# A change to a kernel

A Trainium2 kernel in Tile. Each change is traced through the code before it is run; then its result is given, and at the end why.

## The inputs

From the reference program:

~~~python
D_MODEL = 2048
BATCH = 1
SEQ = 256
DEPTH = 1
N_META = 16
EPS = 1e-6
HEAD_DIM = 64
N_Q_HEADS = 16
N_KV_HEADS = 2
GROUP = N_Q_HEADS // N_KV_HEADS
WINDOW = 128
BLOCK = 128
Q_DIM = N_Q_HEADS * HEAD_DIM
KV_DIM = N_KV_HEADS * HEAD_DIM
LRU_WIDTH = 1024
LRU_BLOCKS = 16
LRU_BW = LRU_WIDTH // LRU_BLOCKS
CONV_W = 4
LRU_C = 8.0
IN_DIM = Q_DIM + 2 * KV_DIM + 2 * LRU_WIDTH
MIX_DIM = Q_DIM + LRU_WIDTH
PEER_HEADS = 8
N_KEYS = 128
N_EXPERTS = N_KEYS * N_KEYS
PEER_TOPK = 16
PEER_DK = 256
PEER_DK_HALF = PEER_DK // 2
PEER_CHUNK = 128
kernel_name = "hymba_swa_rglru_peer_block"
_drawn_inputs = setup_inputs
def setup_inputs(seed: int = 0) -> dict:
    key = jax.random.key(seed)
    ks = jax.random.split(key, 24)
    f32 = jnp.float32
    def nrm(k, shape, scale):
        return jax.random.normal(k, shape, f32) * scale
    def gain(k, shape):
        return 1.0 + 0.02 * jax.random.normal(k, shape, f32)
    u_a = jax.random.uniform(ks[10], (DEPTH, LRU_WIDTH), f32, 0.9, 0.999)
    sig_l = u_a ** (1.0 / LRU_C)
    lru_lambda = jnp.log(sig_l) - jnp.log1p(-sig_l)
    return {
        "x": jax.random.normal(ks[0], (BATCH, SEQ, D_MODEL), f32),
        "meta_tokens": nrm(ks[1], (N_META, D_MODEL), 1.0),
        "norm_mix_g": gain(ks[2], (DEPTH, D_MODEL)),
        "w_in": nrm(ks[3], (DEPTH, D_MODEL, IN_DIM), D_MODEL ** -0.5),
        "b_in": nrm(ks[4], (DEPTH, IN_DIM), 0.02),
        "sinks": nrm(ks[5], (DEPTH, N_Q_HEADS), 0.5),
        "conv_w": nrm(ks[6], (DEPTH, CONV_W, LRU_WIDTH), CONV_W ** -0.5),
        "conv_b": nrm(ks[7], (DEPTH, LRU_WIDTH), 0.02),
        "w_r": nrm(ks[8], (DEPTH, LRU_BLOCKS, LRU_BW, LRU_BW), LRU_BW ** -0.5),
        "b_r": nrm(ks[9], (DEPTH, LRU_BLOCKS, LRU_BW), 0.02),
        "w_i": nrm(ks[11], (DEPTH, LRU_BLOCKS, LRU_BW, LRU_BW), LRU_BW ** -0.5),
        "b_i": nrm(ks[12], (DEPTH, LRU_BLOCKS, LRU_BW), 0.02),
        "lru_lambda": lru_lambda,
        "gn_attn_g": gain(ks[13], (DEPTH, Q_DIM)),
        "gn_lru_g": gain(ks[14], (DEPTH, LRU_WIDTH)),
        "w_out": nrm(ks[15], (DEPTH, MIX_DIM, D_MODEL), MIX_DIM ** -0.5),
        "norm_ffn_g": gain(ks[16], (DEPTH, D_MODEL)),
        "peer_wq": nrm(ks[17], (DEPTH, D_MODEL, PEER_HEADS * PEER_DK), D_MODEL ** -0.5),
        "peer_sub_keys": nrm(ks[18], (DEPTH, PEER_HEADS, 2, N_KEYS, PEER_DK_HALF), PEER_DK_HALF ** -0.5),
        "peer_u": nrm(ks[19], (DEPTH, N_EXPERTS, D_MODEL), D_MODEL ** -0.5),
        "peer_v": nrm(ks[20], (DEPTH, N_EXPERTS, D_MODEL), 0.5),
        "final_norm_g": gain(ks[21], (D_MODEL,)),
    }
def setup_inputs(seed=0):
    import zlib
    import numpy as np
    out = dict(_drawn_inputs(seed))
    spreads = {}
    factors = {'sinks': 7.096, 'b_r': 5.897, 'b_i': 4.55, 'final_norm_g': 2.764}
    for name, (base, spread) in spreads.items():
        noise = np.random.default_rng([zlib.crc32(name.encode()), seed]).standard_normal(out[name].shape)
        drawn = base * np.exp(spread * noise) if base else spread * noise
        out[name] = __import__('jax').numpy.asarray(drawn.astype(out[name].dtype))
    for name, factor in factors.items():
        out[name] = (out[name] * factor).astype(out[name].dtype)
    return out
~~~

## The kernel

This version passes the check below. Parts that the changes do not touch are left out, as marked.

~~~python
from contextlib import ExitStack
import concourse.bass as bass
import concourse.tile as tile
from concourse import mybir
from concourse.masks import make_identity
from concourse._compat import with_exitstack
F32 = mybir.dt.float32
F32R = mybir.dt.float32r
I32 = mybir.dt.int32
U32 = mybir.dt.uint32
AF = mybir.ActivationFunctionType
ALU = mybir.AluOpType
AX = mybir.AxisListType
PSUM = bass.MemoryType.PSUM
DRAM = bass.MemoryType.DRAM
D = 2048
KD = 16
NM = 16
S = 256
T = NM + S
EPS = 1e-6
NEG = -1e30
LOW = -3.0e38
NKEY = 128
NH = 8
TOPK = 16
G1, G2, CW, CB, BR, BI, LAM, GNR, GNA, BIN = 0, 16, 32, 64, 72, 80, 88, 96, 104, 112
NPAR = 138
XB, KB_, VB, QB, GB = 0, 8, 9, 10, 18
NBS = [16, 8, 5, 4, 3, 2, 2, 2]
OFFS = [0, 16, 24, 29, 33, 36, 38, 40]
NCAND = 50
# ... lines 33 to 39 stand in the diff
    V, SC, PE, GP = nc.vector, nc.scalar, nc.tensor, nc.gpsimd
    cst = ctx.enter_context(tc.tile_pool(name="cst", bufs=1))
    st = ctx.enter_context(tc.tile_pool(name="st", bufs=4))
    dr = ctx.enter_context(tc.tile_pool(name="dr", bufs=1, space=DRAM))
    h2_d = dr.tile([128, KD, S], F32, name="h2_d")
# ... lines 45 to 51 stand in the diff
    epsc = cst.tile([128, 1], F32, name="epsc")
    c8 = cst.tile([128, 8], F32, name="c8")
    rs2c = cst.tile([128, 2], F32, name="rs2c")
    sinks = cst.tile([128, 16], F32, name="sinks")
    def pcol(base, i):
        return par[:, base + i:base + i + 1]
    def bcast(ap, shape):
# ... lines 59 to 64 stand in the diff
    def at(slot, fn):
        later.setdefault(slot, []).append(fn)
    def load(src):
        raw = st.tile([128, 1024], F32, tag="raw", name="raw", bufs=3)
        nc.sync.dma_start(raw, src)
        return raw
    def split(raw):
        out = []
# ... lines 73 to 81 stand in the diff
        for k in range(8):
            hi, lo = parts[k // 4]
            c = slice(128 * (k % 4), 128 * (k % 4) + 128)
            PE.matmul(acc, hi[:, c], xh[:, k0 + k, :], start=first and k == 0, stop=False)
            PE.matmul(acc, hi[:, c], xl[:, k0 + k, :], start=False, stop=False)
            PE.matmul(acc, lo[:, c], xh[:, k0 + k, :], start=False, stop=last and k == 7)
    def acc_tile():
        return ps.tile([128, 512], F32, tag="acc", name="acc", bufs=4)
# ... lines 90 to 104 stand in the diff
        p = aux_tile()
        PE.matmul(p[:, :n], ones, ssq, start=True, stop=True)
        sd = pool.tile([128, T], F32, tag="sd", name="sd", bufs=1)
        SC.activation(sd[:, :n], p[:, :n], AF.Sqrt, bias=epsc, scale=1.0 / width)
        V.reciprocal(dst, sd[:, :n])
    f2x, f1x, f0x = ExitStack(), ExitStack(), ExitStack()
    f2 = f2x.enter_context(tc.tile_pool(name="f2", bufs=1))
    f1 = f1x.enter_context(tc.tile_pool(name="f1", bufs=1))
    f0 = f0x.enter_context(tc.tile_pool(name="f0", bufs=1))
    hT = f2.tile([128, KD, T], F32, tag="t3", name="hT")
    xgh = f0.tile([128, KD, T], F32R, name="xgh")
    xgl = f0.tile([128, KD, T], F32R, name="xgl")
    rstd1 = f0.tile([128, T], F32, name="rstd1")
    rstd2 = f2.tile([128, S], F32, name="rstd2")
    ss2 = f2.tile([128, S], F32, name="ss2")
    ssA = f1.tile([128, S], F32, name="ssA")
    ssL = f1.tile([128, S], F32, name="ssL")
    rsA = f1.tile([128, S], F32, name="rsA")
    rsL = f1.tile([128, S], F32, name="rsL")
    masks = f1.tile([128, T], F32, name="masks")
    mask0 = f1.tile([128, NM + 128], F32, name="mask0")
    bd = f1.tile([128, 2, 8, 128], F32, tag="mah", name="bd")
    kT = f1.tile([128, T], F32, name="kT")
    vT = f1.tile([128, T], F32, name="vT")
    vz = f1.tile([128, 3, 2, 128], F32, name="vz")
    xp = f1.tile([128, 2, T + 3], F32, name="xp")
    mLh = f1.tile([128, 8, S], F32R, name="mLh")
    mLl = f1.tile([128, 8, S], F32R, name="mLl")
    mAl = f1.tile([128, 8, S], F32R, name="mAl")
    t1 = f2.tile([128, 2, 8, T], F32, tag="t1", name="lru1")
# ... lines 135 to 146 stand in the diff
        nc.sync.dma_start(hT[:, 12:16, :], hT_d[:, 12:16, :])
    def xg(k):
        SC.activation(xgh[:, k, :], hT[:, k, :], AF.Copy, scale=pcol(G1, k))
# ... lines 150 to 156 stand in the diff
        GP.memset(xp, 0.0)
        GP.memset(bd, 0.0)
        for i, wd in enumerate((wr_d, wi_d)):
            for e in range(2):
                GP.dma_start(bd[64 * e:64 * e + 64, i, :, 64 * e:64 * e + 64],
                             wd[:, e].rearrange("b c d -> c b d"))
        GP.memset(vz, 0.0)
        GP.memset(masks, 0.0)
        GP.affine_select(out=masks[:, NM:NM + 128], in_=masks[:, NM:NM + 128], pattern=[[1, 128]],
                         compare_op=ALU.is_ge, fill=NEG, base=-1, channel_multiplier=-1)
        GP.affine_select(out=masks[:, NM + 128:], in_=masks[:, NM + 128:], pattern=[[-1, 128]],
# ... lines 168 to 184 stand in the diff
        V.scalar_tensor_tensor(sp[1], lam, -1.0, lam, ALU.mult, ALU.max)
        SC.activation(sp[1], sp[1], AF.Exp, scale=-1.0)
        V.tensor_scalar(sp[2], sp[1], 2.0, None, ALU.add)
        V.reciprocal(sp[2], sp[2])
        V.tensor_tensor(sp[1], sp[1], sp[2], ALU.mult)
        V.tensor_tensor(sp[2], sp[1], sp[1], ALU.mult)
        V.tensor_scalar(sp[3], sp[2], 1.0 / 17, 1.0 / 15, ALU.mult, ALU.add)
        for d in (13, 11, 9, 7, 5, 3, 1):
            V.tensor_tensor(sp[3], sp[3], sp[2], ALU.mult)
            V.tensor_scalar(sp[3], sp[3], 1.0 / d, None, ALU.add)
        V.tensor_tensor(sp[3], sp[3], sp[1], ALU.mult)
        V.scalar_tensor_tensor(sp[3], sp[3], 2.0, sp[0], ALU.mult, ALU.add)
        V.tensor_scalar(c8, sp[3], -8.0, None, ALU.mult)
# ... lines 198 to 227 stand in the diff
    CH = [(0, NM), (NM, 128), (NM + 128, 128)]
    def v_rows():
        for c, (o, n) in enumerate(CH):
            p = aux_tile()
            PE.transpose(p[:n, :128], vT[:, o:o + n], ident)
            for e in range(2):
# ... lines 234 to 238 left out
    def q_post(j):
        def post(acc):
            qTs[j] = f1.tile([128, S], F32, tag="q", name="q", bufs=3)
            evict(acc, QB + j, NM, qTs[j])
        return post
    def scores(j, tb):
        nk = NM + 128 * (tb + 1)
        mk = masks if tb else mask0
        q = qTs[j]
        s = f1.tile([128, 2, T + 1], F32, tag="s", name="s", bufs=3)
        nm = f1.tile([128, 4], F32, tag="nm", name="nm", bufs=3)
        for e in range(2):
            p = aux_tile()
            PE.matmul(p[:, :nk], q[64 * e:64 * e + 64, tb * 128:tb * 128 + 128],
                      kT[64 * e:64 * e + 64, :nk], start=True, stop=True)
# ... lines 254 to 261 stand in the diff
        sTs[j, tb] = s
    def turn(j, tb):
        s = sTs.pop((j, tb))
        out = []
        for e in range(2):
            p = aux_tile()
            for c, (o, n) in enumerate(CH[:tb + 2]):
                PE.transpose(p[:n, c * 128:c * 128 + 128], s[:, e, o:o + n], ident)
            pT = f1.tile([128, 3, 128], F32, tag="pT", name="pT", bufs=4)
            V.tensor_copy(pT[:NM, 0, :], p[:NM, 0:128])
            SC.activation(pT[:, 1:tb + 2, :], p[:, 128:128 * (tb + 2)].rearrange("p (c t) -> p c t", t=128), AF.Copy)
            out.append(pT)
        pTs[j, tb] = out
    def weigh(j, tb):
        pT = pTs.pop((j, tb))
        po = aux_tile()
        for e in range(2):
            for c, (o, n) in enumerate(CH[:tb + 2]):
                PE.matmul(po[:, :128], vz[:n, c, e, :], pT[e][:n, c, :], start=(e == 0 and c == 0), stop=(e == 1 and c == tb + 1))
        if tb == 0:
            oTs[j] = f1.tile([128, S], F32, tag="o", name="o", bufs=2)
        V.tensor_copy(oTs[j][:, tb * 128:tb * 128 + 128], po[:, :128])
# ... lines 284 to 290 stand in the diff
            SC.activation(sq, o, AF.Square)
            GP.tensor_tensor(ss, ss, sq, ALU.add)
        SC.activation(mh[:, j, :], o, AF.Copy, scale=pcol(gb, j))
# ... lines 294 to 329 stand in the diff
            if n == 0:
                f0x.close()
                box["f3x"] = ExitStack()
# ... lines 333 to 355 stand in the diff
            if n == 0:
                SC.activation(ss2, h2T[:, n, :], AF.Square)
            else:
                sq = box["f3"].tile([128, S], F32, tag="sq2", name="sq2")
                SC.activation(sq, h2T[:, n, :], AF.Square)
                GP.tensor_tensor(ss2, ss2, sq, ALU.add)
            if n % 4 == 3:
                GP.dma_start(h2_d[:, n - 3:n + 1, :], h2T[:, n - 3:n + 1, :])
# ... lines 364 to 370 stand in the diff
    for n in range(NLEAD, KD):
        add(wout_d[n, 1], out_first(n))
        add(wout_d[n, 0], out_second(n))
    def open_wq():
        box["f3x"].close()
        f1x.close()
        xx = box["xx"] = ExitStack()
        xpool = box["xpool"] = xx.enter_context(tc.tile_pool(name="xpool", bufs=1, side="right"))
# ... lines 379 to 385 stand in the diff
        box["top"] = rp.tile([128, 2, 16, 16], F32, name="top")
        box["tix"] = rp.tile([128, 2, 16, 16], U32, name="tix")
        box["f4x"] = ExitStack()
        f4 = box["f4"] = box["f4x"].enter_context(tc.tile_pool(name="f4", bufs=2))
        box["sk"] = f4.tile([128, 16, NKEY], F32, name="skT", bufs=1)
        GP.dma_start(box["sk"], sk_d)
    def norm2():
        rstd_row(ss2, S, D, rstd2, box["f4"])
        p = aux_tile()
        for tb in range(2):
            PE.matmul(p[:, tb:tb + 1], ss2[:, tb * 128:tb * 128 + 128], ones[:, 0:1], start=True, stop=True)
        SC.activation(rs2c, p[:, 0:2], AF.Sqrt, bias=epsc, scale=1.0 / D)
        V.reciprocal(rs2c, rs2c)
    def xnorm(k):
        tm = box["f4"].tile([128, S], F32, tag="xn", name="xn")
        xh, xl = box["x"]
        V.scalar_tensor_tensor(tm, box["h2T"][:, k, :], pcol(G2, k), rstd2, ALU.mult, ALU.mult)
        SC.activation(xh[:, k, :], tm, AF.Copy)
        V.tensor_tensor(xl[:, k, :], tm, xh[:, k, :].bitcast(F32), ALU.subtract)
    def top_scores(tb, hp):
        s = box["s"][:, tb, hp, :]
        for r in range(2):
            m = box["top"][:, tb, hp, 8 * r:8 * r + 8]
            V.max(out=m, in_=s)
            V.max_index(out=box["tix"][:, tb, hp, 8 * r:8 * r + 8], in_max=m, in_values=s)
            if r == 0:
                V.match_replace(out=s, in_to_replace=m, in_values=s, imm_value=LOW)
    def key_scores(hp):
        q = box.pop(("q", hp))
        p = aux_tile()
        for tb in range(2):
            PE.matmul(p[:, tb * 128:tb * 128 + 128], q[:, tb * 128:tb * 128 + 128], box["sk"][:, hp, :], start=True, stop=True)
        SC.activation(box["s"][:, :, hp, :], p[:, :256].rearrange("p (b k) -> p b k", k=128), AF.Copy)
        for tb in range(2):
            box["tops"].append((tb, hp))
    def wq_post(hp):
        def post(acc):
            q = box["f4"].tile([128, S], F32, tag="q", name="q")
            SC.activation(q, acc, AF.Copy)
            box["q", hp] = q
        return post
# ... lines 427 to 433 stand in the diff
    at(wq0, norm2)
    for hp in range(16):
        s_ = add_block(wq_d[hp], xr_src, S, wq_post(hp))
# ... lines 437 to 450 stand in the diff
        ecan = rp.tile([128, NH, NCAND], F32, name="ecan")
        best = rp.tile([128, NH, 16], F32, name="best")
        pos = rp.tile([128, NH, 16], U32, name="pos")
        posf = rp.tile([128, NH, 16], F32, name="posf")
        es = rp.tile([128, NH, 16], F32, name="es")
# ... lines 456 to 459 left out
        for tb in range(2):
            V.tensor_copy(ixf, tix[:, tb])
            xv = ixf.rearrange("p (h q) k -> p h q k", q=2)[:, :, 0, :]
            V.tensor_scalar(xv, xv, 128.0, None, ALU.mult)
            yield 400
            for src, dst in ((top[:, tb], cand), (ixf, ecan)):
                sv = src.rearrange("p (h q) k -> p h q k", q=2)
                a_, b_ = sv[:, :, 0, :], sv[:, :, 1, :]
                for a in range(8):
                    nb = NBS[a]
                    V.tensor_tensor(dst[:, :, OFFS[a]:OFFS[a] + nb], b_[:, :, 0:nb],
                                    bcast(a_[:, :, a:a + 1], [128, NH, nb]), ALU.add)
                V.tensor_tensor(dst[:, :, 42:50], a_[:, :, 8:16], bcast(b_[:, :, 0:1], [128, NH, 8]), ALU.add)
# ... lines 473 to 483 left out
            for h in range(NH):
# ... lines 485 to 487 left out
                V.tensor_tensor(eq, eq, bcast(ecan[:, h, None, :], [128, 16, NCAND]), ALU.mult)
                yield 900
                V.tensor_reduce(out=es[:, h, :], in_=eq, axis=AX.X, op=ALU.add)
                yield 900
            V.tensor_copy(zs, best[:, :, 0])
            V.tensor_tensor(best, best, bcast(zs[:, :, None], [128, NH, 16]), ALU.subtract)
            SC.activation(best, best, AF.Exp, scale=rs2c[:, tb:tb + 1])
# ... lines 495 to 500 left out
            V.tensor_reduce(out=zs, in_=best, axis=AX.X, op=ALU.add)
            V.reciprocal(zs, zs)
            V.tensor_tensor(best, best, bcast(zs[:, :, None], [128, NH, 16]), ALU.mult)
            yield 400
            p = aux_tile()
            for i, src in enumerate((es, posf, best)):
                PE.transpose(p[:, i * 128:i * 128 + 128], src.rearrange("p h k -> p (h k)"), ident)
# ... lines 508 to 515 stand in the diff
        box["wbx"] = ExitStack()
        wpb = box["wbx"].enter_context(tc.tile_pool(name="wpb", bufs=1, side="right"))
# ... lines 518 to 524 stand in the diff
        for t0 in range(0, S + 2, 2):
            if prev is not None:
                oa, ob, tt = prev
# ... lines 528 to 546 stand in the diff
                pc = p.rearrange("p t c -> p c t")
                for w, lo, hi in ((box["wA"], 0, C_A), (box["wB"], C_A, NKEY)):
                    m = min(max(k, lo), hi)
                    if m > lo:
                        d = w[:, :m - lo, q0:q0 + 4]
                        V.tensor_tensor(d, d, pc[:, lo:m, :], ALU.mult)
                    if m < hi:
                        SC.activation(w[:, m - lo:, q0:q0 + 4], pc[:, m:hi, :], AF.Copy)
                state["t"] = q0 + 4
# ... lines 556 to 561 stand in the diff
                try:
                    state["budget"] -= next(box["r"])
                except StopIteration:
                    to_gates()
                    box["gg"] = gates()
# ... lines 567 to 569 left out
    def wslot(c):
        return box["wA"][:, c, :] if c < C_A else box["wB"][:, c - C_A, :]
    def open_a():
        box["f4x"].close()
        f2x.close()
# ... lines 575 to 580 stand in the diff
    def a_post(c):
        def post(acc):
            if c == C_A - 1 and not state["gates"]:
                for _ in box["r"]:
                    pass
                to_gates()
                box["gg"] = gates()
            w = wslot(c)
            t = state["t"]
            if t > 0:
                tm = box["pa"].tile([128, S], F32, tag="ht", name="ht")
                SC.activation(tm[:, :t], acc[:, :t], AF.Gelu_apprx_tanh)
                if t < S:
                    SC.activation(w[:, t:], acc[:, t:], AF.Gelu_apprx_tanh)
                V.tensor_tensor(w[:, :t], w[:, :t], tm[:, :t], ALU.mult)
            else:
                SC.activation(w, acc, AF.Gelu_apprx_tanh)
            state["c"] = c + 1
        return post
    x_src = lambda: box["x"]
    a0 = len(items)
    at(a0, open_a)
    for c in range(NKEY):
        s_ = add_block(u_d[c], x_src, S, a_post(c))
        at(s_ - 1, lambda: pump(PUMP))
        at(s_, lambda: pump(PUMP))
    def close_a():
        for _ in box["gg"]:
            pass
        box["pax"].close()
# ... lines 611 to 641 stand in the diff
    def b_half(c, hf):
        def fn(parts):
            if c < NKEY - 1:
                for tb in range(2):
                    l = [b_mm(c, hf, tb, parts, q) for q in range(2)]
                    for i in range(3):
                        emit([l[q][i] for q in range(2)])
# ... lines 649 to 654 stand in the diff
                        for h in range(2):
# ... lines 656 to 669 stand in the diff
        def mm():
            for tb in range(2):
                for i in range(2):
                    PE.matmul(box["o"][tb][k // 4][:, (k % 4) * 128:(k % 4) * 128 + 128],
                              hh[:, i, tb * 128:tb * 128 + 128], box["idr"], start=False, stop=False)
        at(box["i"] + 3, mm)
    def finish(tb):
        pb, fin = box["pb"], box["fin"]
        zz = pb.tile([128, 8], F32, tag="zz", name="zz")
        for q in range(4):
            junk = pb.tile([128, 512], F32, tag="junk", name="junk", bufs=1)
            SC.activation(junk, box["o"][tb][q], AF.Square, accum_out=zz[:, q:q + 1])
# ... lines 682 to 693 stand in the diff
    start_up()
    xg(0)
    xg(1)
    nxt = split(raw0[0])
    for k in range(2, 8):
        xg(k)
    consts()
    for i, (src, fn) in enumerate(items):
# ... lines 702 to 711 stand in the diff
        for f in later.pop(i, []):
            f()
    box["bx"].close()
    box["wax"].close()
    box["wbx"].close()
    box["xx"].close()
def _layout(x, meta_tokens, norm_mix_g, w_in, b_in, sinks, conv_w, conv_b, w_r, b_r, w_i, b_i,
# ... lines 719 to 723 left out
    hT = c(h.T.reshape(KD, 128, T).transpose(1, 0, 2))
# ... lines 725 to 733 left out
    def colsT(a):
        return a.reshape(-1, 128).T
    par = c(np.concatenate([
# ... lines 737 to 745 left out
    v = c(peer_v[0].reshape(128, 128, D))
    return {
        "hT": hT, "par": par, "sink": c(sinks[0][np.array(order)]), "fg": c(final_norm_g), "win": win,
# ... lines 749 to 751 left out
def kernel(**inputs):
# ... lines 753 to 758 left out
    out = nc.dram_tensor("out", (S, D), F32, kind="ExternalOutput").ap()
# ... lines 760 to 762 left out
    return r.results[0]["out"].reshape(1, S, D)
~~~

## The check

Each version is built for the chip and then run in the instruction-level simulator with its race detector on. The run must end, and the outputs must be finite and agree with the reference within bounds. A version can fail by a data race, a semaphore race, a deadlock, NaN or inf, wrong values, a read of memory that it has not written, or a refusal by the build. The simulator fills memory that was never written with NaN and refuses most reads of bytes that still belong to an earlier tile. Tile gives a tile its slot at its first write; tiles of one tag take their slots in the order in which the code first writes them, while other ready work may be reordered; a deadlock over slots is found when the kernel is built.

## Change 1, to the kernel above

~~~diff
--- before.py
+++ after.py
@@ -33,7 +33,8 @@
 C_A = 88
 C_B = NKEY - C_A
 NLEAD = 3
-PUMP = 1100.0
+NS1 = 1
+PUMP = 1200.0
 @with_exitstack
 def trunk_kernel(ctx, tc, hT_d, par_d, sink_d, fg_d, win_d, wr_d, wi_d, wout_d, wq_d, sk_d, u_d, v_d, out_d):
     nc = tc.nc
@@ -45,7 +46,6 @@
     ps_x = ExitStack()
     ps = ps_x.enter_context(tc.tile_pool(name="ps", bufs=4, space=PSUM))
     par = cst.tile([128, NPAR], F32, name="par")
-    GP.dma_start(par, par_d)
     ident = cst.tile([128, 128], F32, name="ident")
     iota = cst.tile([128, 128], F32, name="iota")
     ones = cst.tile([128, 128], F32, name="ones")
@@ -59,6 +59,7 @@
         return ap.to_broadcast(shape)
     items = []
     later = {}
+    box = {}
     def add(src, fn):
         items.append((src, fn))
         return len(items) - 1
@@ -73,9 +74,9 @@
         for i in range(2):
             r = raw[:, 512 * i:512 * i + 512]
             hi = st.tile([128, 512], F32R, tag="hi", name="hi")
-            SC.activation(hi, r, AF.Copy)
+            box["hi"] = SC.activation(hi, r, AF.Copy)
             lo = st.tile([128, 512], F32R, tag="lo", name="lo")
-            V.tensor_tensor(lo, r, hi.bitcast(F32), ALU.subtract)
+            box["lo"] = V.tensor_tensor(lo, r, hi.bitcast(F32), ALU.subtract)
             out.append((hi, lo))
         return out
     def mm_half(acc, parts, xh, xl, k0, first, last):
@@ -90,15 +91,15 @@
     def aux_tile():
         return ps.tile([128, 512], F32, tag="aux", name="aux", bufs=4)
     def add_block(w_blk, xs, n, post):
-        box = {}
+        mine = {}
         def first(parts):
-            box["a"] = acc_tile()[:, :n]
+            mine["a"] = acc_tile()[:, :n]
             xh, xl = xs()
-            mm_half(box["a"], parts, xh, xl, 0, True, False)
+            mm_half(mine["a"], parts, xh, xl, 0, True, False)
         def second(parts):
             xh, xl = xs()
-            mm_half(box["a"], parts, xh, xl, 8, False, True)
-            post(box["a"])
+            mm_half(mine["a"], parts, xh, xl, 8, False, True)
+            post(mine["a"])
         add(w_blk[0], first)
         return add(w_blk[1], second)
     def rstd_row(ssq, n, width, dst, pool):
@@ -135,12 +136,16 @@
     t2 = f2.tile([128, 2, 8, T], F32, tag="t2", name="lru2")
     tA, tC = t1[:, 0], t1[:, 1]
     tR, tI = t2[:, 0], t2[:, 1]
-    box = {}
     raw0 = {}
+    seen = set()
     def start_up():
-        nc.sync.dma_start(hT[:, 0:2, :], hT_d[:, 0:2, :])
+        GP.memset(epsc, EPS)
+        warm = f1.tile([128, 1], F32, name="warm")
+        SC.activation(warm, epsc, AF.Copy)
+        nc.sync.dma_start(par, par_d)
+        nc.scalar.dma_start(hT[:, 0:2, :], hT_d[:, 0:2, :])
         raw0[0] = load(items[0][0])
-        nc.sync.dma_start(hT[:, 2:4, :], hT_d[:, 2:4, :])
+        nc.scalar.dma_start(hT[:, 2:4, :], hT_d[:, 2:4, :])
         nc.sync.dma_start(hT[:, 4:8, :], hT_d[:, 4:8, :])
         raw0[1] = load(items[1][0])
         nc.sync.dma_start(hT[:, 8:12, :], hT_d[:, 8:12, :])
@@ -150,7 +155,6 @@
         V.scalar_tensor_tensor(xgl[:, k, :], hT[:, k, :], pcol(G1, k), xgh[:, k, :].bitcast(F32), ALU.mult, ALU.subtract)
     def consts():
         GP.memset(ones, 1.0)
-        GP.memset(epsc, EPS)
         make_identity(nc, ident)
         GP.iota(iota, pattern=[[1, 128]], base=0, channel_multiplier=0, allow_small_or_imprecise_dtypes=True)
         GP.dma_start(sinks, bass.AP(tensor=sink_d.tensor, offset=sink_d.offset, ap=[[0, 128], [1, 16]]))
@@ -168,17 +172,22 @@
                          compare_op=ALU.is_ge, fill=NEG, base=0, channel_multiplier=1)
         GP.memset(mask0[:, :NM], 0.0)
         GP.tensor_copy(mask0[:, NM:], masks[:, NM + 128:])
-    def norm1():
-        sqa = f1.tile([128, 4, T], F32, tag="sqa", name="sqa")
-        sm = [f1.tile([128, T], F32, tag=f"sm{i}", name=f"sm{i}") for i in range(2)]
-        for k in range(0, KD, 4):
+    sm = [f1.tile([128, T], F32, tag=f"sm{i}", name=f"sm{i}") for i in range(2)]
+    def norm1(k):
+        sqa = f1.tile([128, 4, T], F32, tag="sqa", name="sqa", bufs=2)
+        with tc.issue_after(box["hi"].ins):
             SC.activation(sqa, hT[:, k:k + 4, :], AF.Square)
-            d = sm[0] if k == 0 else sm[1]
+        d = sm[0] if k == 0 else sm[1]
+        with tc.issue_after(box["lo"].ins):
             V.tensor_reduce(out=d, in_=sqa.rearrange("p k t -> p t k"), axis=AX.X, op=ALU.add)
             if k:
                 V.tensor_tensor(sm[0], sm[0], sm[1], ALU.add)
-        rstd_row(sm[0], T, D, rstd1, f1)
+        if k == 12:
+            rstd_row(sm[0], T, D, rstd1, f1)
     def decay():
+        with tc.issue_after(box["lo"].ins), tc.issue_after(box["hi"].ins):
+            decay_()
+    def decay_():
         sp = [f1.tile([128, 8], F32, name=f"sp{i}") for i in range(4)]
         lam = par[:, LAM:LAM + 8]
         V.tensor_scalar(sp[0], lam, -1.0, 0.0, ALU.mult, ALU.max)
@@ -198,30 +207,37 @@
     def evict(acc, b, lo_t, dst, func=AF.Identity):
         n = T - lo_t
         tm = f0.tile([128, T], F32, tag="evt", name="evt", bufs=2)
-        V.tensor_tensor(tm[:, :n], acc[:, lo_t:], rstd1[:, lo_t:], ALU.mult)
+        V.tensor_tensor(tm[:, :n], acc, rstd1[:, lo_t:], ALU.mult)
         SC.activation(dst, tm[:, :n], func, bias=pcol(BIN, b))
     def xb_post(b):
         def post(acc):
-            x = xp[:, b % 2, :]
-            evict(acc, XB + b, 0, x[:, 3:])
-            c = tC[:, b, :]
-            V.tensor_scalar(c, x[:, 0:T], pcol(CW, b), pcol(CB, b), ALU.mult, ALU.add)
-            for tap in range(1, 4):
-                V.scalar_tensor_tensor(c, x[:, tap:tap + T], pcol(CW, tap * 8 + b), c, ALU.mult, ALU.add)
+            if b == 0:
+                at(NS1 + 1, lambda: conv(acc, b))
+            else:
+                conv(acc, b)
         return post
+    def conv(acc, b):
+        x = xp[:, b % 2, :]
+        evict(acc, XB + b, 0, x[:, 3:])
+        c = tC[:, b, :]
+        V.tensor_scalar(c, x[:, 0:T], pcol(CW, b), pcol(CB, b), ALU.mult, ALU.add)
+        for tap in range(1, 4):
+            V.scalar_tensor_tensor(c, x[:, tap:tap + T], pcol(CW, tap * 8 + b), c, ALU.mult, ALU.add)
     def lru_gates(b):
         for i, (dst, bb) in enumerate(((tR, BR), (tI, BI))):
             p = aux_tile()
             PE.matmul(p[:, :T], bd[:, i, b, :], tC[:, b, :], start=True, stop=True)
-            SC.activation(dst[:, b, :], p[:, :T], AF.Sigmoid, bias=pcol(bb, b))
+            box["sig"] = SC.activation(dst[:, b, :], p[:, :T], AF.Sigmoid, bias=pcol(bb, b))
         V.tensor_tensor(tC[:, b, :], tI[:, b, :], tC[:, b, :], ALU.mult)
     def lru_decay(b):
-        SC.activation(tA[:, b, :], tR[:, b, :], AF.Exp, scale=c8[:, b:b + 1])
-        SC.activation(tR[:, b, :], tR[:, b, :], AF.Tanh, scale=c8[:, b:b + 1])
+        with tc.issue_after(box["sig"].ins):
+            SC.activation(tA[:, b, :], tR[:, b, :], AF.Exp, scale=c8[:, b:b + 1])
+            box["tanh"] = SC.activation(tR[:, b, :], tR[:, b, :], AF.Tanh, scale=c8[:, b:b + 1])
         SC.activation(tI[:, b, :], tA[:, b, :], AF.Square)
         V.scalar_tensor_tensor(tR[:, b, :], tI[:, b, :], 1.0, tR[:, b, :], ALU.add, ALU.mult)
     def lru_mult(b):
-        SC.activation(tR[:, b:b + 2, :], tR[:, b:b + 2, :], AF.Sqrt, scale=-1.0)
+        with tc.issue_after(box["exp"].ins):
+            box["sqrt"] = SC.activation(tR[:, b:b + 2, :], tR[:, b:b + 2, :], AF.Sqrt, scale=-1.0)
     def lru_scan(b):
         V.tensor_tensor(tC[:, b, :], tC[:, b, :], tR[:, b, :], ALU.mult)
         V.tensor_tensor_scan(tR[:, b, :], tA[:, b, :], tC[:, b, :], 0.0, ALU.mult, ALU.add)
@@ -254,8 +270,9 @@
             V.scalar_tensor_tensor(s[:, e, :nk], p[:, :nk], 0.125, mk[:, :nk], ALU.mult, ALU.add)
         GP.tensor_copy(s[:, :, nk:nk + 1], sinks[:, 2 * j:2 * j + 2].rearrange("p (e o) -> p e o", o=1))
         V.tensor_reduce(out=nm[:, 0:2], in_=s[:, :, :nk + 1], axis=AX.X, op=ALU.max, negate=True)
-        for e in range(2):
-            SC.activation(s[:, e, :nk + 1], s[:, e, :nk + 1], AF.Exp, bias=nm[:, e:e + 1], accum_out=nm[:, 2 + e:3 + e])
+        with tc.issue_after(box["sig"].ins):
+            for e in range(2):
+                box["exp"] = SC.activation(s[:, e, :nk + 1], s[:, e, :nk + 1], AF.Exp, bias=nm[:, e:e + 1], accum_out=nm[:, 2 + e:3 + e])
         V.reciprocal(nm[:, 2:4], nm[:, 2:4])
         for e in range(2):
             V.tensor_scalar(s[:, e, :nk], s[:, e, :nk], nm[:, 2 + e:3 + e], None, ALU.mult)
@@ -284,7 +301,8 @@
         if tb == 1:
             mixed(oTs.pop(j), j, GNA, ssA, box["mAh"], mAl)
     def mixed(o, j, gb, ss, mh, ml):
-        if j == 0:
+        if id(ss) not in seen:
+            seen.add(id(ss))
             SC.activation(ss, o, AF.Square)
         else:
             sq = f1.tile([128, S], F32, tag="sq", name="sq", bufs=2)
@@ -294,36 +312,43 @@
         V.scalar_tensor_tensor(ml[:, j, :], o, pcol(gb, j), mh[:, j, :].bitcast(F32), ALU.mult, ALU.subtract)
     def gate_post(b):
         def post(acc):
-            g = f1.tile([128, S], F32, tag="g", name="g", bufs=2)
-            evict(acc, GB + b, NM, g, AF.Gelu_apprx_tanh)
-            V.tensor_tensor(g, g, tR[:, b, NM:], ALU.mult)
-            mixed(g, b, GNR, ssL, mLh, mLl)
+            g = f1.tile([128, S], F32, tag="g", name="g", bufs=4)
+            V.tensor_tensor(g, acc, rstd1[:, NM:], ALU.mult)
+            at(max(box["i"], 42 + b), lambda: gate_mix(b, g))
         return post
+    def gate_mix(b, g):
+        with tc.issue_after(box["sqrt"].ins):
+            SC.activation(g, g, AF.Gelu_apprx_tanh, bias=pcol(BIN, GB + b))
+        V.tensor_tensor(g, g, tR[:, b, NM:], ALU.mult)
+        mixed(g, b, GNR, ssL, mLh, mLl)
     xg_src = lambda: (xgh, xgl)
+    xt_src = lambda: (xgh[:, :, NM:], xgl[:, :, NM:])
     for b in range(8):
         s_ = add_block(win_d[XB + b], xg_src, T, xb_post(b))
-        at(s_ + 1, lambda b=b: lru_gates(b))
+        at(s_ + 2, lambda b=b: lru_gates(b))
     s_ = add_block(win_d[KB_], xg_src, T, lambda acc: evict(acc, KB_, 0, kT))
     s_ = add_block(win_d[VB], xg_src, T, lambda acc: evict(acc, VB, 0, vT))
     at(s_ + 1, v_rows)
-    at(2, decay)
+    at(7, decay)
+    for k in range(4):
+        at(NS1 + k // 2, lambda k=k: norm1(4 * k))
     def open_mAh():
         box["mAh"] = f1.tile([128, 8, S], F32R, tag="mah", name="mAh")
     at(18, open_mAh)
     for b in range(8):
-        at(18 + b, lambda b=b: lru_decay(b))
-        at(27 + b, lambda b=b: lru_scan(b))
+        at(18 + 2 * b, lambda b=b: lru_decay(b))
+        at(40 + b // 2, lambda b=b: lru_scan(b))
     for b in range(0, 8, 2):
-        at(26, lambda b=b: lru_mult(b))
+        at(39, lambda b=b: lru_mult(b))
     for j in range(8):
-        s_ = add_block(win_d[QB + j], xg_src, T, q_post(j))
+        s_ = add_block(win_d[QB + j], xt_src, S, q_post(j))
         for tb in range(2):
             at(s_ + 1 + tb, lambda j=j, tb=tb: scores(j, tb))
             at(s_ + 3 + tb, lambda j=j, tb=tb: turn(j, tb))
             at(s_ + 4 + tb, lambda j=j, tb=tb: weigh(j, tb))
     at(s_ + 7, lambda: rstd_row(ssA, S, 1024, rsA, f1))
     for b in range(8):
-        s_ = add_block(win_d[GB + b], xg_src, T, gate_post(b))
+        s_ = add_block(win_d[GB + b], xt_src, S, gate_post(b))
     accs = {}
     def out_first(n):
         def fn(parts):
@@ -333,23 +358,26 @@
                 box["f3"] = box["f3x"].enter_context(tc.tile_pool(name="f3", bufs=2))
                 box["xr"] = [f2.tile([128, KD, S], F32R, tag=t, name=f"xr{t}") for t in ("t1", "t2")]
                 box["h2T"] = f2.tile([128, KD, S], F32, tag="t3", name="h2T")
-            accs[n] = acc_tile().rearrange("p (h t) -> p h t", t=S)
-            mm_half(accs[n][:, 0, :], parts, box["mAh"], mAl, 0, True, True)
-            hb = box["f3"].tile([128, S], F32, tag="hb", name="hb", bufs=4)
-            GP.dma_start(hb, hT_d[:, n, NM:])
+            acc = acc_tile()[:, :S]
+            mm_half(acc, parts, box["mAh"], mAl, 0, True, True)
+            if n % 4 == 0:
+                box["hb"] = box["f3"].tile([128, 4, S], F32, tag="hb", name="hb", bufs=2)
+                GP.dma_start(box["hb"], hT_d[:, n:n + 4, NM:])
+            hb = box["hb"][:, n % 4, :]
             ha = box["f3"].tile([128, S], F32, tag="ha", name="ha", bufs=4)
-            V.tensor_tensor(ha, accs[n][:, 0, :], rsA, ALU.mult)
+            V.tensor_tensor(ha, acc, rsA, ALU.mult)
             GP.tensor_tensor(ha, ha, hb, ALU.add)
-            accs[n] = (accs[n], ha)
+            accs[n] = ha
         return fn
     def out_second(n):
         def fn(parts):
-            acc, ha = accs.pop(n)
+            ha = accs.pop(n)
+            acc = acc_tile()[:, :S]
             xrh, xrl = box["xr"]
             h2T = box["h2T"]
-            mm_half(acc[:, 1, :], parts, mLh, mLl, 0, True, True)
+            mm_half(acc, parts, mLh, mLl, 0, True, True)
             hl = box["f3"].tile([128, S], F32, tag="hl", name="hl")
-            V.tensor_tensor(hl, acc[:, 1, :], rsL, ALU.mult)
+            V.tensor_tensor(hl, acc, rsL, ALU.mult)
             V.tensor_tensor(h2T[:, n, :], hl, ha, ALU.add)
             SC.activation(xrh[:, n, :], h2T[:, n, :], AF.Copy, scale=pcol(G2, n))
             V.scalar_tensor_tensor(xrl[:, n, :], h2T[:, n, :], pcol(G2, n), xrh[:, n, :].bitcast(F32), ALU.mult, ALU.subtract)
@@ -364,7 +392,7 @@
         return fn
     for n in range(NLEAD):
         s_ = add(wout_d[n, 1], out_first(n))
-        if n == 0:
+        if n == 1:
             at(s_, lambda: rstd_row(ssL, S, 1024, rsL, f1))
     for n in range(NLEAD):
         add(wout_d[n, 0], out_second(n))
@@ -379,7 +407,7 @@
         box["x"] = [xpool.tile([128, KD, S], F32R, tag=t, name=t) for t in ("xh", "xl")]
         idp = xx.enter_context(tc.tile_pool(name="idp", bufs=1, side="right"))
         box["id"] = [idp.tile([128, S], F32, name=f"idT{i}") for i in range(2)]
-        box["g"] = [idp.tile([128, S], F32R, name=f"gT{i}") for i in range(2)]
+        box["g"] = idp.tile([128, S], F32, name="gT")
         rx = box["rx"] = ExitStack()
         rp = box["rp"] = rx.enter_context(tc.tile_pool(name="rp", bufs=1, side="right"))
         box["s"] = rp.tile([128, 2, 16, NKEY], F32, name="s_sb")
@@ -427,7 +455,8 @@
     box["tops"] = []
     def do_top():
         if box["tops"]:
-            top_scores(*box["tops"].pop(0))
+            with tc.issue_after(box["lo"].ins):
+                top_scores(*box["tops"].pop(0))
     xr_src = lambda: box["xr"]
     wq0 = len(items)
     at(wq0 - 1, open_wq)
@@ -437,14 +466,12 @@
         at(s_ + 1, lambda hp=hp: key_scores(hp))
         at(s_, lambda hp=hp: xnorm(hp))
         at(s_, do_top)
-        if hp % 2:
-            at(s_ - 1, do_top)
     state = {"c": 0, "t": 0, "budget": 0.0, "gates": False}
     def routing():
         rp, top, tix, idT = box["rp"], box["top"], box["tix"], box["id"]
-        gh, gl = box["g"]
+        gT = box["g"]
         while box["tops"]:
-            do_top()
+            top_scores(*box["tops"].pop(0))
             yield 1010
         ixf = rp.tile([128, 16, 16], F32, name="ixf")
         cand = rp.tile([128, NH, NCAND], F32, name="cand")
@@ -508,8 +535,7 @@
             sl = slice(tb * 128, tb * 128 + 128)
             V.tensor_copy(idT[0][:, sl], p[:, 0:128])
             V.tensor_copy(idT[1][:, sl], p[:, 128:256])
-            SC.activation(gh[:, sl], p[:, 256:384], AF.Copy)
-            V.tensor_tensor(gl[:, sl], p[:, 256:384], gh[:, sl].bitcast(F32), ALU.subtract)
+            SC.activation(gT[:, sl], p[:, 256:384], AF.Copy)
             yield 900
     def to_gates():
         box["rx"].close()
@@ -518,7 +544,7 @@
         box["wB"] = wpb.tile([128, C_B, S], F32, name="wB")
         state["gates"] = True
     def gates():
-        idT, (gh, gl) = box["id"], box["g"]
+        idT, gT = box["id"], box["g"]
         pa = box["pa"]
         prev = None
         p = None
@@ -528,19 +554,17 @@
                 if tt % 4 == 0:
                     p = aux_tile().rearrange("p (t c) -> p t c", c=128)
                 for i in range(2):
-                    for h in range(2):
-                        PE.matmul(p[:, tt % 4 + i, :], ob[:, h, i, :], oa[:, i, :], start=h == 0, stop=h == 1)
+                    PE.matmul(p[:, tt % 4 + i, :], ob[:, i, :], oa[:, i, :], start=True, stop=True)
             if t0 < S:
                 sl = slice(t0, t0 + 2)
-                oa = pa.tile([128, 2, 128], F32R, tag="oa", name="oa", bufs=2)
+                oa = pa.tile([128, 2, 128], F32, tag="oa", name="oa", bufs=2)
                 on = pa.tile([128, 2, 128], F32, tag="on", name="on", bufs=2)
-                ob = pa.tile([128, 2, 2, 128], F32R, tag="ob", name="ob", bufs=2)
+                ob = pa.tile([128, 2, 128], F32, tag="ob", name="ob", bufs=2)
                 io = bcast(iota[:, None, :], [128, 2, 128])
                 V.tensor_tensor(oa, io, bcast(idT[0][:, sl, None], [128, 2, 128]), ALU.is_equal)
                 V.tensor_tensor(on, io, bcast(idT[1][:, sl, None], [128, 2, 128]), ALU.is_equal)
-                for h, g in ((0, gh), (1, gl)):
-                    for i in range(2):
-                        SC.activation(ob[:, h, i, :], on[:, i, :], AF.Copy, scale=g[:, t0 + i:t0 + i + 1].bitcast(F32))
+                for i in range(2):
+                    SC.activation(ob[:, i, :], on[:, i, :], AF.Copy, scale=gT[:, t0 + i:t0 + i + 1])
             if prev is not None and prev[2] % 4 == 2:
                 q0 = prev[2] - 2
                 k = state["c"]
@@ -556,6 +580,9 @@
             prev = (oa, ob, t0) if t0 < S else None
             yield "slot"
     def pump(ns):
+        with tc.issue_after(box["lo"].ins):
+            pump_(ns)
+    def pump_(ns):
         state["budget"] = min(state["budget"] + ns, 1500.0)
         if not state["gates"]:
             while state["budget"] > 0:
@@ -575,6 +602,7 @@
         box["wax"] = ExitStack()
         wpa = box["wax"].enter_context(tc.tile_pool(name="wpa", bufs=1))
         box["wA"] = wpa.tile([128, C_A, S], F32, name="wA")
+        box["ws"] = box["wax"].enter_context(tc.tile_pool(name="ws", bufs=3))
         box["pax"] = ExitStack()
         box["pa"] = box["pax"].enter_context(tc.tile_pool(name="pa", bufs=2))
         box["r"] = routing()
@@ -611,31 +639,31 @@
         ps_x.close()
         box["bx"] = ExitStack()
         pob = box["bx"].enter_context(tc.tile_pool(name="pob", bufs=1, space=PSUM, reuse_waits="tile"))
-        pb = box["pb"] = box["bx"].enter_context(tc.tile_pool(name="pb", bufs=2))
+        pb = box["pb"] = box["bx"].enter_context(tc.tile_pool(name="pb", bufs=2, reuse_waits="tile"))
         box["o"] = [[pob.tile([128, 512], F32, name=f"oacc{tb}_{q}") for q in range(4)] for tb in range(2)]
-        box["hring"] = box["xpool"].tile([128, 2, 2, S], F32R, tag="xh", name="hring")
-        fin = box["fin"] = box["xpool"].tile([128, 8, 512], F32, tag="xl", name="fin")
-        GP.dma_start(fin[:, 0:4, :], bass.AP(tensor=fg_d.tensor, offset=fg_d.offset, ap=[[0, 128], [512, 4], [1, 512]]))
         idr = box["idr"] = pb.tile([128, 128], F32R, name="idr", bufs=1)
         V.tensor_copy(idr, ident)
-        w_split(0)
+        box["hring"] = pb.tile([128, 2, 2, S], F32R, name="hring", bufs=1)
+        box["fin2"] = box["xpool"].tile([128, 4, 512], F32, tag="xh", name="fin2")
+        fin = box["fin"] = box["xpool"].tile([128, 8, 512], F32, tag="xl", name="fin")
+    def load_fg():
+        with tc.issue_after(box["hrd"].ins):
+            GP.dma_start(box["fin"][:, 0:4, :], bass.AP(tensor=fg_d.tensor, offset=fg_d.offset, ap=[[0, 128], [512, 4], [1, 512]]))
     def w_split(c):
-        pb = box["pb"]
-        wh = pb.tile([128, 2, S], F32R, tag="wh", name="wh")
-        wl = pb.tile([128, 2, S], F32R, tag="wl", name="wl")
-        src = box["wA"][:, c:c + 2, :] if c < C_A else box["wB"][:, c - C_A:c - C_A + 2, :]
+        wh = box["ws"].tile([128, S], F32R, tag="wh", name="wh")
+        wl = box["ws"].tile([128, S], F32R, tag="wl", name="wl")
+        src = wslot(c)
         SC.activation(wh, src, AF.Copy)
         V.tensor_tensor(wl, src, wh.bitcast(F32), ALU.subtract)
         box["w", c] = (wh, wl)
     def b_mm(c, hf, tb, parts, q):
-        wh, wl = box["w", c - c % 2]
+        wh, wl = box["w", c]
         ts_ = slice(tb * 128, tb * 128 + 128)
-        ci = c % 2
         o = box["o"][tb][hf * 2 + q]
         vh, vl = parts[q]
         first, last = c == 0, c == NKEY - 1
-        return ((o, wh[:, ci, ts_], vh, first, False), (o, wh[:, ci, ts_], vl, False, False),
-                (o, wl[:, ci, ts_], vh, False, last))
+        return ((o, wh[:, ts_], vh, first, False), (o, wh[:, ts_], vl, False, False),
+                (o, wl[:, ts_], vh, False, last))
     def emit(l):
         for o, a, b, s0, s1 in l:
             PE.matmul(o, a, b, start=s0, stop=s1)
@@ -649,6 +677,8 @@
             else:
                 if hf == 0:
                     box["last"] = parts
+                    warm = box["pb"].tile([128, 1], F32, name="warm", bufs=1)
+                    SC.activation(warm, box["w", c][0][:, 0:1].bitcast(F32), AF.Sqrt, scale=0.0)
                 else:
                     both = (box["last"], parts)
                     for tb in range(2):
@@ -656,14 +686,14 @@
                             for q in range(2):
                                 emit(b_mm(c, h, tb, both[h], q))
                         finish(tb)
-            if c % 2 == 0 and hf == 1 and c + 2 < NKEY:
+            if hf == 0 and c + 2 < NKEY:
                 w_split(c + 2)
             if c % 8 == 4 and hf == 0:
                 residual(c // 8)
         return fn
     def residual(k):
         hr = box["pb"].tile([128, S], F32, tag="hr", name="hr")
-        GP.dma_start(hr, h2_d[:, k, :])
+        box["hrd"] = GP.dma_start(hr, h2_d[:, k, :])
         hh = box["hring"][:, k % 2]
         SC.activation(hh[:, 0, :], hr, AF.Copy)
         V.tensor_tensor(hh[:, 1, :], hr, hh[:, 0, :].bitcast(F32), ALU.subtract)
@@ -682,12 +712,19 @@
         V.tensor_reduce(out=zz[:, 4:5], in_=zz[:, 0:4], axis=AX.X, op=ALU.add)
         SC.activation(zz[:, 5:6], zz[:, 4:5], AF.Sqrt, bias=epsc, scale=1.0 / D)
         V.reciprocal(zz[:, 6:7], zz[:, 5:6])
-        for q in range(4):
-            ot = fin[:, 4 + q, :]
-            V.scalar_tensor_tensor(ot, box["o"][tb][q], zz[:, 6:7], fin[:, q, :], ALU.mult, ALU.mult)
+        for q in (3, 0, 1, 2):
+            ot = box["fin2"][:, q, :] if tb else fin[:, 4 + q, :]
+            if q == 3:
+                SC.activation(ot, box["o"][tb][q], AF.Copy, scale=zz[:, 6:7])
+                GP.tensor_tensor(ot, ot, fin[:, q, :], ALU.mult)
+            else:
+                V.scalar_tensor_tensor(ot, box["o"][tb][q], zz[:, 6:7], fin[:, q, :], ALU.mult, ALU.mult)
             nc.sync.dma_start(out_d[tb * 128:tb * 128 + 128, q * 512:q * 512 + 512], ot)
     b0 = len(items)
+    at(b0 - 3, lambda: w_split(0))
+    at(b0 - 3, lambda: w_split(1))
     at(b0 - 1, close_a)
+    at(b0 + 200, load_fg)
     for c in range(NKEY):
         for hf in range(2):
             add(v_d[c, :, hf * 1024:hf * 1024 + 1024], b_half(c, hf))
@@ -702,10 +739,9 @@
         box["i"] = i
         cur = nxt
         if i == 0:
-            nxt = split(raw0[1])
             for k in range(8, KD):
                 xg(k)
-            norm1()
+            nxt = split(raw0[1])
         elif i + 1 < len(items):
             nxt = split(load(items[i + 1][0]))
         fn(cur)
~~~

### Trace

1. Hunks in order:
 - `NS1 = 1`, `PUMP` 1100 to 1200.
 - `par` load moves to the sync queue in `start_up`; `epsc` memset moves there too, with a `warm` tile.
 - `box` is created earlier; `split` records `hi` and `lo`; `add_block` uses `mine`.
 - `hT[:, 0:4]` loads move to the scalar queue.
 - `norm1(k)` is cut in four, `sqa` bufs 2; `decay` is wrapped.
 - `evict` takes `acc` unsliced; `conv` of block 0 is deferred.
 - `issue_after` edges are added around LRU, scores, gates, tops and pump.
 - `g` bufs 4, `gate_mix` deferred; Q and G blocks use 256 columns.
 - `out_first`/`out_second` use separate `acc` tiles; `hb` is four wide, bufs 2.
 - `rsL` moves one slot; one `gT` replaces the pair; `oa`/`ob` become F32.
 - `ws` pool (bufs 3) holds one-chunk `wh`/`wl`; `hring` moves to `pb`; `fin2` takes tag `xh`; `load_fg`, `warm` and a new `finish` order arrive.

2. Start. `xg(0)` reads `par` and `hT`; both DMAs are traced in `start_up`, called first. `SC.activation(warm, epsc, AF.Copy)` follows `GP.memset(epsc, EPS)`. `ones` is written in `consts()`, before the item loop and before `rstd_row` uses it. Item 0 uses k 0..7; `xg(8..15)` is traced at i == 0, before item 1 reads it.

3. Is `rstd1` written before `conv` of block 0? Block 0 is items 0 and 1. `norm1(0)`, `norm1(4)` sit at slot 1, `norm1(8)`, `norm1(12)` at slot 2. The post at item 1 appends `conv` to slot 2, behind the two registered earlier. `norm1(12)` ends with `rstd_row(sm[0], ...)`, so the row exists. `sm[0]` is set by k == 0 and then accumulated. Block 1 posts at item 3.

4. LRU slots. `conv(b)` runs at 2 for b=0 and at 2b+1 after; `lru_gates(b)` is at 2b+3, that is 3, 5, ..., 17. `bd` is last read at 17 and `open_mAh` is at 18. `decay` at 7 writes `c8` before slot 18. `lru_decay` runs 18..32, `lru_mult` at 39, `lru_scan` 40..43. `box["sig"]` exists from 3; `box["exp"]` from slot 22; `box["sqrt"]` from 39. All keys are set before use.

5. Shapes. K, V and X blocks have n=272 with `lo_t` 0; Q has n=256 and `T - NM` = 256, matching `rstd1[:, 16:]`. `xt_src` slices columns 16..271, so keeping the old `acc[:, lo_t:]` would have been wrong and its removal fits.

6. Gate blocks. Posts occur at 37, 39, ..., 51; `max(box["i"], 42 + b)` gives 42, 43, 44, 45, 46, 47, 49, 51. For the last three the slot equals the current item. Are callbacks popped after `fn`? The post runs in `fn(cur)`, and `for f in later.pop(i, [])` follows it, so they run. The scan of block b is at 40 + b//2, before each mix. At most three `g` tiles wait at once, with four slots. At item 52 `f0x.close()` comes after the last `rstd1` read at 51, and `gate_mix` touches no `f0` tile. The `t1`/`t2` tiles are re-tagged at 52, after `tR` is read.

7. `ssL` finishes at 51; `rstd_row(ssL...)` is at 53; `out_second(0)` is item 55. `seen` makes the first call for each sum a write rather than an accumulate. `hb`: n=0 loads planes 0..3, used by n=0..3; n=4 loads the next. `ha` holds at most three leads in four slots.

8. Could the `issue_after` edges close a loop? Each runs from an instruction already traced to a later one on the same engine. `lo` of item i+1 needs hi/lo slots freed by item i-1's matmuls, all traced before `pump(i)`. Nothing earlier needs the delayed work, so the edges point forward only.

9. Is `w_split(0)` at b0-3 ahead of the gates? `close_a` drains `gg` only at b0-1, so a late generator would leave chunk 0 ungated. Slots with a pump number 256; b0-3 comes after 254 of them. `gates` yields once per pass, 129 passes. Routing must therefore end within about 124 pumps, some 148 µs of budget. `key_scores` makes 32 tops; one pop per hp from hp=1 to 15 leaves 17, costing 17 × 1010 = 17170. Each tb prints 8 × 1800 plus 1700, about 16100; some yields and the pump's gate step are left out. Doubling the printed sum gives about 82000, or 68 pumps, and 68 + 129 = 197. The margin is wide, and chunks after `t` reaches 256 are gated in `a_post`.

10. Gate matmuls: `p[:, tt % 4 + i, :]`, 128 columns each, `start=True, stop=True`. Four in one bank each clear its bits, but none accumulates afterwards and the data stays. Both operands are F32. `gT` is written by ScalarE from PSUM before `rx` closes and lives in `idp`.

11. `ws` ring. `w_split(c + 2)` at (c, hf 0) takes the slot of c-1, whose last read was (c-1, hf 1). Live: c, c+1, c+2, three slots. c=125 makes 127; c=126 and 127 make none.

12. Space in bytes, tiles rounded to 32. cst 2272, st 28672, wA 90112, ws 3×2×1024 = 6144, xpool 32768, idp 3072, wB 40960: 204000. Phase A adds pa: ht, oa, on, ob, 2048 each = 8192, giving 212192. Phase B adds idr 512, hring 4096, hr 2048, junk 2048, zz 64, warm 32 = 8800, giving 212800. The Trainium skill puts usable space at about 208 KiB; very little remains. The old phase B was 211744. It fits, narrowly.
 Phase 1: f2 54272, f0 38080, f1 about 82100, cst and st 30944, near 205400; it fits.

13. Phase B reads. `hrd` is set from c=4; `load_fg` at b0+200 follows `residual(12)`. `fin[:, 0:4]` is filled before `finish`; outputs use `fin[:, 4+q]` for tb 0 and `fin2` for tb 1. The last residual matmuls are at b0+251, before c=127. `warm` reads `box["w", 127]`, made at c=125; its square root is of zero times a finite value. For q=3 ScalarE evacuates PSUM, and GpSimd multiplies two SBUF operands, which is legal.

14. Weighing. No ordering or value fault is found. The riskiest access is the early `w_split(0)`, closed by the pump count of 129 `yield "slot"` passes against 254 pumps. The remaining doubt is the narrow space margin, which points to H if it breaks. The forecast is a pass.

Verdict before the run: it passes the check (chance of passing: 79 in 100).

### Result

The version passed the check.

## Why change 1 passed

A near version read memory that it had not written, or went out of bounds:

~~~text
RuntimeError: Attempt to read data for sbuf tensor rstd1_87 (id: 17) accessed memory that's uninitialized
~~~

From that version to this one (the hunks that bear on the fault; 7 others are left out):

~~~diff
--- before.py
+++ after.py
@@ -212,11 +212,16 @@
     def xb_post(b):
         def post(acc):
-            x = xp[:, b % 2, :]
-            evict(acc, XB + b, 0, x[:, 3:])
-            c = tC[:, b, :]
-            V.tensor_scalar(c, x[:, 0:T], pcol(CW, b), pcol(CB, b), ALU.mult, ALU.add)
-            for tap in range(1, 4):
-                V.scalar_tensor_tensor(c, x[:, tap:tap + T], pcol(CW, tap * 8 + b), c, ALU.mult, ALU.add)
+            if b == 0:
+                at(NS1 + 1, lambda: conv(acc, b))
+            else:
+                conv(acc, b)
         return post
+    def conv(acc, b):
+        x = xp[:, b % 2, :]
+        evict(acc, XB + b, 0, x[:, 3:])
+        c = tC[:, b, :]
+        V.tensor_scalar(c, x[:, 0:T], pcol(CW, b), pcol(CB, b), ALU.mult, ALU.add)
+        for tap in range(1, 4):
+            V.scalar_tensor_tensor(c, x[:, tap:tap + T], pcol(CW, tap * 8 + b), c, ALU.mult, ALU.add)
     def lru_gates(b):
         for i, (dst, bb) in enumerate(((tR, BR), (tI, BI))):
~~~

The place most exposed is `conv` of block 0, whose `evict` reads `rstd1`. `rstd1` is written only by `rstd_row(sm[0], T, D, rstd1, f1)` inside `norm1` when `k == 12`. That call now sits in slot `NS1 + 3 // 2` = 2, after item 2's `fn`. Block 0's post runs inside `fn` of item 1, so an immediate `evict` would be traced before any write of `rstd1`, and Tile would have no earlier write to order the read behind.

The line that keeps this right is `at(NS1 + 1, lambda: conv(acc, b))` for `b == 0`. The two `norm1` callbacks of slot 2 were registered while the items were built. `conv` is appended while item 1 runs, so it is called third. Block 1 posts at item 3 and needs no delay.

The near version called `evict(acc, XB + b, 0, x[:, 3:])` directly in `post`, and its message names `rstd1_87` as uninitialized, which matches. The deciding rule comes from the code: slot order must put the write before the read. In the kernel before the change the whole `norm1()` ran at `i == 0`, ahead of item 1, and that protected the same read. The near version's seven other differing hunks are not printed. The printed hunk alone accounts for this read.

On a chip. No chip run of this version is shown, and a pass in the simulator leaves that open.

The trace in hindsight. The forecast was right, and step 3 decided it by placing `norm1(12)` before the deferred `conv` in slot 2. Step 9 has one false number: "Doubling the printed sum gives about 82000". The printed sum is 17170 + 32200 = 49370, doubled 98740, about 83 pumps; 83 + 129 = 212, still under 254. The 82000 doubles only the per-`tb` part. Step 9 also leans on left-out yields and on the unseen gate step of the pump, with the doubling as a guess. The byte totals of step 12 for phases A and B recount as stated, 212800 against about 208 KiB. The pass settles the doubts over space and over the early `w_split(0)` for this check.

To carry over. When a computation is cut into callbacks spread over later slots, compare the slot of its final write with the first consumer's slot, including consumers called directly inside an item's function, and check the registration order where both share a slot.
